# A change to a kernel

A Trainium2 kernel in raw Bass. Each change is traced through the code before it is run; then its result is given, and at the end why.

## The inputs

From the reference program:

~~~python
D_MODEL = 1024
BATCH = 1
SEQ = 256
DEPTH = 1
HEAD_DIM = 64
N_HEADS_MOBA = 8
N_HEADS_SB = 8
MOBA_WIDTH = N_HEADS_MOBA * HEAD_DIM
SB_WIDTH = N_HEADS_SB * HEAD_DIM
N_BRANCHES = 2
IN_WIDTH = 3 * MOBA_WIDTH + 3 * SB_WIDTH + N_BRANCHES * D_MODEL
MOBA_BLOCK = 256
MOBA_TOPK = 3
MOBA_Q_CHUNK = 16
SB_Q_BLOCK = 128
D_FF = 2816
CONV_WIDTH = 3
REL_BUCKETS = 32
REL_MAX_DIST = 128
NORM_EPS = 1e-6
NEG_INF = -1e30
DEPTH_2 = 2
GRID_W = 64
CTX_LEN = 256
EPS = 1e-6
A_WIDTH = D_MODEL // 2
A_CONV_W = 31
B_GROUPS = 4
B_WIDTH = D_MODEL // 2
B_GROUP_DIM = B_WIDTH // B_GROUPS
C_WIDTH = D_MODEL // 2
C_CONV_W = 3
N_Q_HEADS = (D_MODEL // 2) // HEAD_DIM
N_KV_HEADS = max(N_Q_HEADS // 4, 1)
Q_GROUP = N_Q_HEADS // N_KV_HEADS
ATT_WIDTH = N_Q_HEADS * HEAD_DIM
KV_WIDTH = N_KV_HEADS * HEAD_DIM
WINDOW = 128
BLOCK = 128
ROPE_BASE = 10000.0
NEG_INF_2 = -1e30
EVEN_IN = 3 * A_WIDTH + 2 * B_WIDTH
EVEN_MIX = A_WIDTH + B_WIDTH
ODD_MIX = C_WIDTH + ATT_WIDTH
def setup_inputs(seed=0):
    out = dict(first_inputs(seed))
    for name, value in second_inputs(seed + 1).items():
        if name != "x":
            out[name + "_2"] = value
    return out
def setup_inputs(seed=0):
    import zlib
    import numpy as np
    out = dict(_drawn_inputs(seed))
    spreads = {}
    factors = {'b_conv': 4.628,
     'ctx_2': 16.248,
     'c_ctx_2': 7.575,
     'e_norm_2': 8.0,
     'e_b_mod_2': 5.238,
     'e_a_conv_b_2': 8.0,
     'e_a_ln_g_2': 8.0,
     'e_a_ln_b_2': 8.0,
     'e_a_pw_b_2': 8.0,
     'o_norm_2': 7.673,
     'o_b_mod_2': 3.637,
     'o_sink_2': 8.0,
     'final_norm_2': 8.43}
    for name, (base, spread) in spreads.items():
        noise = np.random.default_rng([zlib.crc32(name.encode()), seed]).standard_normal(out[name].shape)
        drawn = base * np.exp(spread * noise) if base else spread * noise
        out[name] = __import__('jax').numpy.asarray(drawn.astype(out[name].dtype))
    for name, factor in factors.items():
        out[name] = (out[name] * factor).astype(out[name].dtype)
    return out
~~~

## The kernel

This version passes the check below. Parts that the changes do not touch are left out, as marked.

~~~python
import numpy as np
from contextlib import ExitStack
import concourse.bass as bass
from concourse import mybir
F32 = mybir.dt.float32
F32R = mybir.dt.float32r
BF16 = mybir.dt.bfloat16
ALU = mybir.AluOpType
ACT = mybir.ActivationFunctionType
AX_X = mybir.AxisListType.X
P = 128
T = 256
D = 1024
KT = D // P
# ... lines 15 to 19 left out
SPL = 3
EPS = 1e-6
NEG = -1e30
# ... lines 23 to 27 left out
LIN_EOUT = LIN_PW + 1
LIN_OIN = LIN_EOUT + 4
LIN_OOUT = LIN_OIN + 13
# ... lines 31 to 36 left out
LIN_OPEN = 1
# ... lines 38 to 49 left out
def stream_order():
# ... lines 51 to 65 left out
    for j in range(LIN_EIN, N_LIN):
        n = 2 if j == LIN_EOUT + 4 else int(j == LIN_EIN + 3 or LIN_EOUT < j < LIN_EOUT + 4 or LIN_OIN + 4 <= j < LIN_OIN + 8)
# ... lines 68 to 87 left out
C0 = {"ident": 0, "ones": 128}
# ... lines 89 to 94 left out
def build(nc, xs_d, cond_d, vec_d, rel_d, w_d, fw_d, c0_d, c1_d, c2_d, c3_d, diff_d, out_d):
    ctx = ExitStack()
    with ctx:
# ... lines 98 to 100 left out
        def sem(name):
            if name not in sems:
                sems[name] = ctx.enter_context(nc.semaphore(name))
            return sems[name]
        raw = sb("raw", [P, RAW, CHUNK])
        w_hi = sb("w_hi", [P, SPL, CHUNK], F32R)
        w_lo = sb("w_lo", [P, SPL, CHUNK], F32R)
# ... lines 108 to 122 left out
        arena = sb("arena", [P, 10496])
        att = sb("att", [P, 7 * 384])
        rstd = sb("rstd", [P, 2 * T])
        psum = ctx.enter_context(nc.psum_tensor("psum", [P, 8, 512], F32))
        bank = [psum[:, i, :] for i in range(4)]
        wide = psum[:, 4:8, :]
        proj = arena[:, 0:6144].rearrange("p (c n) -> p c n", n=512)
        gate = arena[:, 6144:10240]
        cond_ada = gate[:, 3072:4096]
        cond_row, ones_row = arena[0:1, 0:3 * D], arena[0:1, 3 * D:3 * D + P]
# ... lines 133 to 135 left out
        gain_sq = arena[:, 4096:6144].rearrange("p (k n) -> p k n", n=T)
        rstd2 = arena[:, 6144:6400]
# ... lines 138 to 140 left out
        w_first = arena[:, 4096:8192].rearrange("p (j n) -> p j n", n=CHUNK)
# ... lines 142 to 147 left out
        BLOCKS = (slice(0, 128), slice(128, 384))
        def exponents(p):
            return wide[:, 2 * (p % 2):2 * (p % 2) + 2, 0:384]
        mix = arena[:, 0:2048]
        mix2 = arena[:, 2048:3072]
        cv = arena[:, 3072:3584].rearrange("p (t n) -> p t n", n=T)
        cg = arena[:, 3584:4096].rearrange("p (t n) -> p t n", n=T)
        gain_rows = arena[:, 6400:7424].rearrange("p (k n) -> p k n", n=P)
# ... lines 156 to 166 left out
        u_pad = arena[:, 0:4 * 4 * UW].rearrange("p (t s b n) -> p t s b n", t=4, s=2, b=2)
        UDATA = (8, 7)
        b_val = arena[:, 2304:4352].rearrange("p (t n) -> p t n", n=512)
        sgate = arena[:, 4352:8448].rearrange("p (t n) -> p t n", n=512)
        conv = arena[:, 8448:10496].rearrange("p (t n) -> p t n", n=512)
        ln_tmp = arena[:, 0:2048].rearrange("p (t n) -> p t n", n=512)
        glu = arena[:, 4352:5376].rearrange("p (t n) -> p t n", n=512)
        y_b = b_val
        four = [att[:, 512 * n:512 * (n + 1)] for n in range(4)]
        diffs = [att[:, 1024 + 2 * UW * n:1024 + 2 * UW * (n + 1)].rearrange("p (s n) -> p s n", s=2) for n in range(2)]
        tap_sum = att[:, 2304:2364]
        both_taps = [att[:, 1600 + T * n:1600 + T * (n + 1)].rearrange("p (s n) -> p s n", s=2) for n in range(2)]
        q_raw = arena[:, 0:1024]
        q_rot = arena[:, 1024:2048].rearrange("p (t n) -> p t n", n=T)
        k_all = arena[:, 2048:2560]
        k_raw = arena[:, 2560:2816]
        v_tok = arena[:, 3072:3584].rearrange("p (t n) -> p t n", n=P)
        rot_tmp = arena[:, 3584:4608]
# ... lines 185 to 190 stand in the diff
        w_prob = [[att[:, 1024 * n + 512 * b:1024 * n + 512 * (b + 1)] for b in range(2)] for n in range(2)]
        w_pt = [[consts[:, 1024 * n + 512 * b:1024 * n + 512 * (b + 1)] for b in range(2)] for n in range(2)]
        ident16, band16, past16 = mask16[:, 0:P], mask16[:, P:3 * P], mask16[:, P:2 * P]
        def col(name, i):
            return vec[:, bass.ds(VEC[name] + i, 1)]
        def modc(m, t, v=0):
            return modv[:, mod_col(m, t, v):mod_col(m, t, v) + 1]
        def shift_col(base, k, v=0):
            step = 2 if base == ADA_SH_M else 1
            return modc(base + step * (k // 2), k % 2, v)
        def u_rows(t, parity, m, n=T // 2):
            return u_pad[:, t, :, parity, m:m + n]
        def conv_half(t, parity):
            return conv[:, t, T * parity:T * (parity + 1)].rearrange("p (s n) -> p s n", s=2)
        def by_parity(tile, parity):
            return tile.rearrange("p (s n b) -> p b s n", s=2, b=2)[:, parity]
        def halves(b):
            return b[:, 0:T], b[:, T:2 * T]
        def four_of(g, s):
            return four[s + 2 if g == 3 else s]
        def four_bank(g, s):
            return wide[:, s, :] if g % 2 else bank[2 * s]
        def y_b_bank(g):
            return wide[:, 2, :] if g % 2 else bank[1]
# ... lines 215 to 238 left out
        def eout_k(i, t, s):
            return slice(s * T, (s + 1) * T), 2 * i + t
# ... lines 241 to 292 left out
        def _(act):
            me = Steps(act, "act_steps")
            act.dma_start(cond_row, bass.AP(cond_d.tensor, 0, [[0, 1], [1, 3 * D]])).then_inc(sem("cond_loaded"), 16)
            def split(j, slot=None, rslot=None, arrived=None):
                if isinstance(j, int):
                    if j >= N_LIN:
                        return
                    r = RAW_OF_LIN[j]
                    slot, rslot, arrived = j % SPL, r % RAW, 16 * (r // RAW + 1)
                act.wait_ge(sem(f"arrived{rslot}"), arrived)
                if not isinstance(j, int) or j >= SPL:
                    act.wait_ge(sem("lin_done"), LIN_OPEN + j - (SPL - 1))
                if j == AS_LOADED:
                    nc.scalar.copy(w_hi[:, slot, 0:D], raw[:, rslot, 0:D]).then_inc(sem("first_hi_half"), 1)
                    nc.scalar.copy(w_hi[:, slot, D:2 * D], raw[:, rslot, D:2 * D]).then_inc(sem("hi_done"), 1)
                    return
                nc.scalar.copy(w_hi[:, slot, :], raw[:, rslot, :]).then_inc(sem("hi_done"), 1)
# ... lines 310 to 320 left out
            def rstd_of(name):
# ... lines 322 to 326 left out
                nc.scalar.activation(out, out, ACT.Exp, scale=-0.5).then_inc(sem("rstd_ready"), 1)
# ... lines 328 to 356 left out
            for v in range(2):
                act.wait_ge(sem("cond_spread"), 4 + 2 * v)
                nc.scalar.copy(cond[:, v, :], wide[:, 2 * v:2 * v + 2, :].rearrange("p b n -> p (b n)")
# ... lines 360 to 364 left out
            def take_out(j):
                act.wait_ge(sem("lin_done"), LIN_OPEN + j + 1)
# ... lines 367 to 371 left out
            for j in range(1, LIN_GATE):
                split(j + 2)
                if j == 7:
                    act.wait_ge(sem("c0_loaded"), 16)
                    act.wait_ge(sem("c1_loaded"), 16)
                    nc.scalar.copy(ident16, c0[:, C0["ident"]:C0["ident"] + P]).then_inc(sem("mask16_set"), 1)
                    nc.scalar.copy(past16, past).then_inc(sem("mask16_set"), 1)
                take_out(j)
                if j == 2:
                    act.wait_ge(sem("bias_row"), 1)
                    nc.scalar.copy(urow, bank[3][0:8, 0:384]).then_inc(sem("bias_row_out"), 1)
# ... lines 383 to 396 left out
            def transposed_out(p):
# ... lines 398 to 400 left out
                nc.scalar.copy(pt, scores).then_inc(sem("pt_ready"), 1)
# ... lines 402 to 415 left out
            def attention_hi(p):
                act.wait_ge(sem("pv_stick"), p + 1)
                nc.scalar.copy(h_hi[:, p::4, T:2 * T], values.rearrange("p (a n) -> p a n", a=2)).then_inc(sem("att_hi"), 1)
            for h in range(NH):
# ... lines 420 to 434 left out
                act.wait_ge(sem("lin_done"), LIN_OPEN + j + 1)
                nc.scalar.copy(gate[:, 512 * h:512 * (h + 1)], bank[0]).then_inc(sem("gate_evac"), 1)
            act.wait_ge(sem("pv_moba"), 4)
            nc.scalar.copy(h_hi[:, 3, T:2 * T], values[:, 0:T]).then_inc(sem("att_hi"), 1)
            weights_out(3)
            act.wait_ge(sem("gate_evac"), NH)
            for n in range(2):
                if n:
                    split(LIN_BR + 2)
                for two in range(2):
                    g = gate[:, 2048 * two + 1024 * n:2048 * two + 1024 * (n + 1)]
                    nc.scalar.activation(g, g, ACT.Sigmoid).then_inc(sem("gates_ready"), 1)
                    if n == 0 and two == 0:
                        act.wait_ge(sem("pv_stick"), 4)
                        nc.scalar.copy(h_hi[:, 7, T:2 * T], values[:, T:2 * T]).then_inc(sem("att_hi"), 1)
# ... lines 450 to 458 left out
            for n in range(2):
                act.wait_ge(sem("mixed"), n + 1)
                nc.scalar.copy(h_hi[:, 4 * n:4 * n + 4, 0:T],
# ... lines 462 to 479 left out
            def value_part(c):
# ... lines 481 to 485 left out
                act.wait_ge(sem("lin_done"), LIN_OPEN + j + 1)
# ... lines 487 to 489 left out
            def gate_part(c):
                j = ffn_up(c) + 1
                split(j + 2)
                act.wait_ge(sem("lin_done"), LIN_OPEN + j + 1)
                conv_first(1, cg, c)
            def product_hi(c):
# ... lines 496 to 500 left out
                if 0 < c < FF_STEPS - 2:
                    act.wait_ge(sem("lin_done"), LIN_OPEN + ffn_down(c - 1) + 1)
                elif c == FF_STEPS - 1:
                    act.wait_ge(sem("lin_done"), LIN_OPEN + ffn_down(c - 2) + 1)
                nc.scalar.copy(ffn_g(c)[0], cv).then_inc(sem("g_hi_done"), 1)
# ... lines 506 to 526 left out
            nc.scalar.activation(rstd2, rstd2, ACT.Exp, scale=-0.5).then_inc(sem("rstd_ready"), 1)
# ... lines 528 to 534 left out
            nc.scalar.copy(fold[:, :, 0, :], bank[0][:, :].rearrange("p (g n) -> p g n", g=4)).then_inc(sem("fold_ready"), 1)
            nc.scalar.copy(fold[:, :, 1, :], bank[1][:, :].rearrange("p (g n) -> p g n", g=4)).then_inc(sem("fold_ready"), 1)
            def chunk_banks(i):
                b = 2 * (i % 2)
                return wide[:, b:b + 2, :]
            def fourier_evac(g):
                for s in range(2):
# ... lines 542 to 546 left out
                    nc.scalar.copy(four_of(g, s), four_bank(g, s)).then_inc(sem("four_ready"), 1)
            def fourier_out(g):
                act.wait_ge(sem("four_b"), 2 * g + 2)
                nc.scalar.copy(y_b[:, g, :], y_b_bank(g)).then_inc(sem("y_b_raw"), 1)
            for i in range(10):
                split(LIN_EIN + i + 2)
                act.wait_ge(sem("lin_done"), LIN_OPEN + LIN_EIN + i + 1)
                src = chunk_banks(i)
                if i < 4 and i % 2 == 0:
                    for parity in (1, 0):
                        first = UDATA[parity]
                        ins = nc.scalar.copy(u_pad[:, i:i + 2, :, parity, first:first + T // 2].rearrange("p t s n -> p (t s) n"),
# ... lines 559 to 563 left out
                elif i < 6:
                    ins = nc.scalar.copy(b_val[:, 2 * (i - 4):2 * (i - 4) + 2, :], src)
# ... lines 566 to 581 left out
            me.mark(nc.scalar.activation(rstd[:, :], wide[:, 3, :], ACT.Ln, bias=EPS_AP, scale=1.0 / 512))
# ... lines 583 to 586 left out
            for t in range(5):
# ... lines 588 to 592 left out
                if t:
                    act.wait_ge(me.sem, silu_at[t - 1])
                    nc.scalar.copy(h_hi[:, t - 1, :], conv[:, t - 1, :]).then_inc(sem("u_hi"), 1)
# ... lines 596 to 598 left out
            for t in range(4):
                act.wait_ge(sem("y_a"), 2 * t + 2)
                nc.scalar.copy(h_hi[:, 4 + t, :], ln_tmp[:, t, :]).then_inc(sem("y_hi"), 1)
            act.wait_ge(sem("lin_done"), LIN_OPEN + LIN_PW + 1)
            for t in range(4):
                act.wait_ge(sem("y_b"), t + 1)
                nc.scalar.copy(h_hi[:, t, :], y_b[:, t, :]).then_inc(sem("y_hi"), 1)
            act.wait_ge(sem("u_lo"), 4)
            act.dma_start(c3, c3_d).then_inc(sem("c3_loaded"), 16)
            load_ln_exp()
            def odd_square(s, k):
                act.wait_ge(sem("eout_evac"), eout_evacuated(k, s))
                square("odd_ctx" if s else "odd_x", k)
            for i in range(4):
                split(LIN_EOUT + i + 2)
                for k in range(2 * i, 2 * i + 2):
                    for s in range(2 if i < 3 else 1):
                        odd_square(s, k)
            rstd_of("odd_x")
            shift_hi("odd_x")
# ... lines 619 to 639 stand in the diff
                    if p >= 2:
                        act.wait_ge(sem("wpv_done"), p - 1)
                    nc.scalar.copy(w_pt[p % 2][b], bank[2 + b][:, :]).then_inc(sem("wpt_ready"), 1)
            def oin_evac(c):
                act.wait_ge(sem("lin_done"), LIN_OPEN + LIN_OIN + 3 + c + 1)
                src = wide[:, c % 2, :].rearrange("p (t n) -> p t n", n=T)
                if c < 4:
                    ins = nc.scalar.copy(ccx[:, c:c + 2, 1:1 + T], src)
                elif c < 6:
                    ins = nc.scalar.copy(cb[:, 2 * c - 8:2 * c - 6, :], src)
                elif c < 8:
                    ins = nc.scalar.copy(cg_ag[:, 2 * (c - 6):2 * (c - 6) + 2, :], src)
# ... lines 652 to 657 stand in the diff
                split(LIN_OIN + 4 + p + 2)
                act.wait_ge(sem("wneg_max"), p + 1)
                if p >= 2:
                    act.wait_ge(sem("wt_done"), 2 * (p - 1))
                for b in range(2):
                    v = 2 * p + b
                    nc.scalar.activation(w_prob[p % 2][b], bank[b][:, :], ACT.Exp, bias=small[:, 16 + v:17 + v], scale=QK,
                                         accum_out=small[:, 32 + b:33 + b]).then_inc(sem("wexp"), 1)
                nc.scalar.activation(small[:, 34:36], small[:, 38:40], ACT.Exp).then_inc(sem("wexp"), 1)
                if p == W_PAIRS - 1:
                    act.wait_ge(sem("oin_evac"), 6)
                    nc.scalar.activation(cg_ag[:, 0:4, :], cg_ag[:, 0:4, :], ACT.Silu).then_inc(sem("silu_gates"), 1)
                if p:
                    window_pt(p - 1)
                if p + 1 not in (1, 3):
                    oin_evac(p + 1)
            split(LIN_OOUT + 1)
            window_pt(W_PAIRS - 1)
            act.wait_ge(sem("y_c"), 1)
            nc.scalar.copy(h_hi[:, 0:4, T:2 * T], y_c).then_inc(sem("yo_hi"), 1)
            for half in range(2):
                if half:
                    oin_evac(9)
                act.wait_ge(sem("y_d"), half + 1)
                nc.scalar.copy(h_hi[:, 4 + 2 * half:6 + 2 * half, T:2 * T],
                               rot_tmp[:, 512 * half:512 * (half + 1)].rearrange("p (t n) -> p t n", n=T)
# ... lines 684 to 694 left out
        def _(dve):
            me = Steps(dve, "dve_steps")
            def mod(m, rslot, arrived, j, slot, both=None, part=None):
# ... lines 698 to 703 left out
                if not isinstance(j, int) or j >= SPL:
                    dve.wait_ge(sem("lin_done"), LIN_OPEN + j - (SPL - 1))
# ... lines 706 to 728 left out
            def mod_static(m, j, part=None):
                r = RAW_OF_MOD[m]
                mod(m, r % RAW, 16 * (r // RAW + 1), j, j % SPL, part=part)
            def split(j, slot=None, rslot=None, mod_before=None, done=0):
                if isinstance(j, int):
                    if j >= N_LIN:
                        return
                    slot, rslot = j % SPL, RAW_OF_LIN[j] % RAW
                if isinstance(j, int):
                    for mod_before in mods_before(j)[done:]:
                        mod_static(mod_before, j)
                    mod_before = (mods_before(j) or [None])[-1]
                if mod_before is not None:
                    dve.wait_ge(sem("mod_done"), mod_before + 1)
                dve.wait_ge(sem("hi_done"), j + 1 - AS_LOADED)
                nc.vector.tensor_tensor(w_lo[:, slot, :], raw[:, rslot, :], w_hi[:, slot, :].bitcast(F32),
                                        ALU.subtract).then_inc(sem("lo_done"), 1)
# ... lines 746 to 759 left out
            def norm(name, coefs_before, rstd_of=None, ks=range(KT), chunk=None):
# ... lines 761 to 763 left out
                dve.wait_ge(sem("rstd_ready"), n + 1)
# ... lines 765 to 779 left out
                                                       ALU.add, ALU.subtract).then_inc(sem("norm_lo"), 1)
# ... lines 781 to 787 left out
            def first_scaled(p0, p1, done, count):
# ... lines 789 to 795 left out
                dve.wait_ge(sem("rstd_ready"), 1)
# ... lines 797 to 804 left out
                                                   ALU.subtract).then_inc(sem("norm_lo"), 1)
# ... lines 806 to 819 left out
            for n, (hi, lo) in enumerate((("first_hi_half", "first_lo_half"), ("hi_done", "lo_done"))):
                part = slice(D * n, D * (n + 1))
# ... lines 822 to 872 left out
            for i in range(4):
                n, two = i // 2, i % 2
                dve.wait_ge(sem("lin_done"), LIN_OPEN + LIN_BR + i + 1)
                dve.wait_ge(sem("gates_ready"), i + 1)
                src = wide[:, 2 * two:2 * two + 2, :].rearrange("p b n -> p (b n)")
# ... lines 878 to 896 left out
            for i in range(4):
# ... lines 898 to 905 left out
                if i < 3:
                    dve.wait_ge(sem("lin_done"), LIN_OPEN + LIN_OUT + i + 1)
                for t in range(2):
# ... lines 909 to 911 left out
                    if k == 7:
                        dve.wait_ge(sem("lin_done"), LIN_OPEN + LIN_OUT + 4)
# ... lines 914 to 958 left out
            for k in range(KT):
                if k % 2 == 0:
                    if k < 6:
                        dve.wait_ge(sem("down_bank"), k // 2 + 1)
                    else:
                        dve.wait_ge(sem("lin_done"), LIN_OPEN + LIN_EIN)
                nc.vector.scalar_tensor_tensor(xs[:, k, 0:T], wide[:, k // 2, (k % 2) * T:(k % 2 + 1) * T],
# ... lines 966 to 1047 left out
            for pair in ((0, 1), (2,), (3,)):
                for t in pair:
                    if t < 3:
                        dve.wait_ge(sem("pw_tile"), t + 1)
                    else:
                        dve.wait_ge(sem("lin_done"), LIN_OPEN + LIN_PW + 1)
                    for parity in range(2):
                        pw = wide[:, t, T * parity:T * (parity + 1)].rearrange("p (s n) -> p s n", s=2)
# ... lines 1056 to 1070 left out
            def eout_evac(i, t, s):
                c, k = eout_k(i, t, s)
                nc.vector.scalar_tensor_tensor(xs[:, k, c], wide[:, 2 * (i % 2) + t, c], shift_col(E_GT, k, s),
                                               xs[:, k, c], ALU.mult, ALU.add).then_inc(sem("eout_evac"), 1)
            dve.wait_ge(sem("final_scaled"), KT)
            for i in range(4):
                if i == 2:
                    for m in mods_before(LIN_OIN):
                        mod_static(m, LIN_OIN)
                elif i < 2:
                    split(LIN_EOUT + i + 2)
                if i < 3:
                    dve.wait_ge(sem("lin_done"), LIN_OPEN + LIN_EOUT + i + 1)
                    for t in range(2):
                        for s in range(2):
                            eout_evac(i, t, s)
                if i == 2:
                    split(LIN_OIN, done=2)
                    mod_bias(36, 44)
                    coefficients(32, "o_norm", mod_row(O_SC, 0))
                    coefficients(40, "o_norm", mod_row(O_SC, 1))
            for t in range(2):
                dve.wait_ge(sem("eout_x"), t + 1)
                eout_evac(3, t, 0)
            for k in (0, 2, 4):
                dve.wait_ge(sem("sq_odd_ctx"), k + 2)
                nc.vector.tensor_tensor(gain_sq[:, k, :], gain_sq[:, k, :], gain_sq[:, k + 1, :],
                                        ALU.add).then_inc(sem("odd_ctx_added"), 1)
            split(LIN_OIN + 1)
            norm("odd_x", 7)
            dve.wait_ge(sem("lin_done"), LIN_OPEN + LIN_EOUT + 4)
            for t in range(2):
# ... lines 1103 to 1130 stand in the diff
                dve.wait_ge(sem("ws_done"), p + 1)
                for b in range(2):
                    me.mark(nc.vector.reduce_max(small[:, 60 + b:61 + b], bank[b][:, :], AX_X, negate=True))
                me.wait()
                nb = small[:, 16 + 2 * p:18 + 2 * p]
                me.mark(nc.vector.scalar_tensor_tensor(nb, small[:, 60:62], QK, neg_sinks[:, t, :], ALU.mult, ALU.min))
                me.wait()
                if p:
                    dve.wait_ge(sem("wexp"), 3 * p)
                nc.vector.tensor_tensor(small[:, 38:40], nb, sinks[:, t, :], ALU.add).then_inc(sem("wneg_max"), 1)
                split(LIN_OIN + 4 + p + 2)
                if p in (0, 2):
                    c = p + 1
                    dve.wait_ge(sem("lin_done"), LIN_OPEN + LIN_OIN + 3 + c + 1)
                    dve.wait_ge(sem("oin_evac"), c // 2 + 1)
                    dst = ccx[:, c - 1:c + 1, 1:1 + T]
                    nc.vector.tensor_tensor(dst, dst, wide[:, 1, :].rearrange("p (t n) -> p t n", n=T),
                                            ALU.mult).then_inc(sem("ccx_done"), 1)
# ... lines 1149 to 1177 left out
            for half in range(2):
                dve.wait_ge(sem("oin_evac"), 7 + half)
                dve.wait_ge(sem("wpv_done"), 4 if half == 0 else 8)
                yd = rot_tmp[:, 512 * half:512 * (half + 1)]
                nc.vector.tensor_tensor(yd, wide[:, 2 + half, :],
                                        cg_ag[:, 4 + 2 * half:6 + 2 * half, :].rearrange("p t n -> p (t n)"),
                                        ALU.mult).then_inc(sem("y_d"), 1)
                dve.wait_ge(sem("yo_hi"), half + 2)
                nc.vector.tensor_tensor(h_lo[:, 4 + 2 * half:6 + 2 * half, T:2 * T],
                                        yd.rearrange("p (t n) -> p t n", n=T),
                                        h_hi[:, 4 + 2 * half:6 + 2 * half, T:2 * T].bitcast(F32),
# ... lines 1189 to 1198 left out
            for i in range(4):
                if i < 3:
                    dve.wait_ge(sem("lin_done"), LIN_OPEN + LIN_OOUT + i + 1)
                for t in range(2):
# ... lines 1203 to 1205 left out
                    if k == 7:
                        dve.wait_ge(sem("lin_done"), LIN_OPEN + LIN_OOUT + 4)
# ... lines 1208 to 1218 left out
            dve.wait_ge(sem("rstd_ready"), 7)
# ... lines 1220 to 1224 left out
        def _(pe):
            mm = nc.tensor.matmul
            ident, ones = c0[:, 0:P], c0[:, P:2 * P]
            def triple(out, w, x, start, stop, skip=False):
                for n, (a, b) in enumerate(((0, 0), (0, 1), (1, 0))):
                    last = mm(out, w[a], x[b], start=start and n == 0, stop=stop and n == 2, skip_group_check=skip)
                return last
            def whl(slot, a, n):
                return w_hi[:, slot, a:a + n], w_lo[:, slot, a:a + n]
            def hhl(k, a, n):
                return h_hi[:, k, a:a + n], h_lo[:, k, a:a + n]
            def features(j, slot, outs, a, n, order=None, ready=None):
                pe.wait_ge(sem("lo_done"), j + 1 - AS_LOADED)
                order = order or [(k, k) for k in range(KT)]
                for m in range(2):
                    for i, (k, hk) in enumerate(order):
                        if ready and m == 0:
                            ready(hk)
                        last = triple(outs[m], whl(slot, 256 * k + P * m, P), hhl(hk, a, n), i == 0, i == KT - 1)
                last.then_inc(sem("lin_done"), 1)
            def tokens(j, slot, outs, a):
                pe.wait_ge(sem("lo_done"), j + 1 - AS_LOADED)
                for m in range(2):
                    for k in range(KT):
                        last = triple(outs[m], hhl(k, a + P * m, P), whl(slot, 256 * k, 256), k == 0, k == KT - 1)
                last.then_inc(sem("lin_done"), 1)
            def sum_squares(name, ks=range(KT)):
                n, s = NORMS[name][:2]
                for k in ks:
                    pe.wait_ge(sem(f"sq_{name}"), k + 1)
                    last = mm(bank[2 + s][:, s * T:(s + 1) * T], ones, square_tmp(name)[:, k, :], start=(k == 0), stop=(k == KT - 1))
                    if n == 0 and k == 0:
                        last.then_inc(sem("lin_done"), LIN_OPEN)
                    if k == KT - 1:
                        last.then_inc(sem("sumsq"), 1)
            def staggered(j, first, second, ready):
                pe.wait_ge(sem("lo_done"), j + 2 - AS_LOADED)
                for k in range(KT):
                    ready(k)
                    for n, outs in ((0, first), (1, second[:1])):
                        for m, out in enumerate(outs):
                            last = triple(out, whl((j + n) % SPL, 256 * k + P * m, P), hhl(k, 0, T), k == 0 and m == 0,
                                          k == KT - 1, skip=True)
                            if k == KT - 1 and n == 0 and m == 1:
                                last.then_inc(sem("lin_done"), 1)
                for k in range(KT):
                    last = triple(second[1], whl((j + 1) % SPL, 256 * k + P, P), hhl(k, 0, T), k == 0, k == KT - 1)
                last.then_inc(sem("lin_done"), 1)
            def tile_ready(name):
                return lambda k: pe.wait_ge(sem("norm_lo"), TILE_AT[name, k])
            pe.wait_ge(sem("cond_loaded"), 16)
            pe.wait_ge(sem("ones_row_set"), 1)
            def spread(n):
                mm(bank[n] if n < 2 else wide[:, n - 2, :], ones_row, cond_row[:, 512 * n:512 * (n + 1)], start=True,
# ... lines 1279 to 1282 left out
            for n in range(14):
                mm(bank[3], zeros[:, 0:P], zeros[:, :], start=True, stop=True)
# ... lines 1285 to 1291 left out
            mm(bank[3][0:8, 0:384], rel[:, :], onehot, start=True, stop=True).then_inc(sem("bias_row"), 1)
            def first_chunks(j, ks):
                for k in ks:
                    pe.wait_ge(sem("first_tile"), k + 1)
                    for m in range(2):
                        a = 256 * k + P * m
                        last = mm(halves(bank[j])[m], w_first[:, j, a:a + P], h_first[:, k, :],
                                  start=(k == 0 and m == 0), stop=(k == KT - 1), skip_group_check=True)
                if k == KT - 1:
                    last.then_inc(sem("lin_done"), 1)
# ... lines 1302 to 1308 left out
            for m in range(2):
                for k in range(KT):
# ... lines 1311 to 1316 left out
                    last = triple(halves(bank[0])[m], whl(AS_LOADED, 256 * k + P * m, P), hhl(k, 0, T), k == 0, k == KT - 1)
            last.then_inc(sem("lin_done"), 1)
            for j in range(AS_LOADED + 1, LIN_GATE):
                pe.wait_ge(sem("proj_evac"), j - 1)
                if j % 6 < 4:
                    features(j, j % SPL, halves(bank[j % 2]), 0, T)
                else:
                    tokens(j, j % SPL, halves(bank[j % 2]), 0)
# ... lines 1325 to 1332 left out
            def moba_scores(p):
                if p:
                    pe.wait_ge(sem("pt_ready"), p)
                for block, rows, keys in ((BLOCKS[0], (0, 128), (0, 128)), (BLOCKS[1], (128, 256), (0, 256))):
                    for b in range(2):
                        mm(scores[:, b, block], q_of(2 * p + b, 0, *rows), k_of(2 * p + b, 0, *keys), start=block is BLOCKS[0],
                           stop=False, skip_group_check=True)
                for b in range(2):
                    h = 2 * p + b
                    pe.wait_ge(sem(f"trev_loaded{h % TREV}"), 16 * (h // TREV + 1))
                    mm(scores[:, b, BLOCKS[0]], anti, trev[:, h % TREV, 128:256], start=False, stop=False, skip_group_check=True)
                    last = mm(scores[:, b, BLOCKS[1]], anti, trev[:, h % TREV, :], start=False, stop=True, skip_group_check=True)
                last.then_inc(sem("scores_done"), 1)
            def stick_scores(p):
# ... lines 1347 to 1349 left out
                for keys, queries, out in ((0, 0, slice(0, 256)), (128, 128, slice(256, 384))):
                    for b in range(2):
                        mm(z[:, b, out], k_of(2 * p + b, 1, keys, keys + 128), q_of(2 * p + b, 1, queries, 256), start=keys == 0,
                           stop=False, skip_group_check=True)
                for b in range(2):
                    for c in (0, 256):
                        last = mm(z[:, b, c:c + P], ident16, past16, start=False, stop=True, skip_group_check=True)
                last.then_inc(sem("z_done"), 1)
            def transposed_probs(p):
                pe.wait_ge(sem("prob_ready"), 4 * p + 4)
                for b in range(2):
                    for c in range(3):
                        last = nc.tensor.transpose(scores[:, b, P * c:P * (c + 1)], prob[:, b, P * c:P * (c + 1)], ident)
                last.then_inc(sem("pt_done"), 1)
            def stick_exponents(p):
                pe.wait_ge(sem("soft_ready"), p + 1)
                z = exponents(p)
                for b in range(2):
                    mm(z[:, b, 0:256], tri, soft[:, b, 0:256], start=False, stop=True, skip_group_check=True)
                    mm(z[:, b, 256:384], tri, soft[:, b, 256:384], start=False, stop=True, skip_group_check=True)
                for b in range(2):
                    last = mm(z[:, b, 128:256], rest, soft[:, b, 256:384], start=False, stop=True, skip_group_check=True)
                last.then_inc(sem("e_done"), 1)
            def weighted_values(p, branch):
# ... lines 1374 to 1378 left out
                for out, m, part in ((slice(c, c + T), 0, slice(0, T)), (slice(c + P, c + T), 1, slice(T, T + P))):
                    for b in range(2):
                        last = mm(values[HD * b:HD * (b + 1), out], v_of(2 * p + b, branch, m), w[:, b, part], start=m == 0,
# ... lines 1382 to 1385 left out
            pe.wait_ge(sem("mask16_set"), 2)
            for h in range(NH):
# ... lines 1388 to 1401 left out
                features(j, j % SPL, halves(bank[0]), 0, T)
            weighted_values(3, 0)
            stick_exponents(3)
            for i in range(4):
# ... lines 1406 to 1410 left out
                for m in range(4):
                    if i == 0 and m == 3:
                        weighted_values(3, 1)
                    out = wide[:, 2 * (i % 2) + m // 2, (m % 2) * T:(m % 2 + 1) * T]
                    for k in range(4):
                        last = triple(out, whl(j % SPL, 512 * k + P * m, P), hhl(4 * (i % 2) + k, T, T), k == 0, k == 3)
                last.then_inc(sem("lin_done"), 1)
            pe.wait_ge(sem("gate_evac"), 8)
            for half in range(2):
                pe.wait_ge(sem("mixed_lo"), half + 1)
                for i in range(2):
                    j = LIN_OUT + i
                    if not half:
                        pe.wait_ge(sem("lo_done"), j + 1 - AS_LOADED)
                    for m in range(2):
                        for k in range(4 * half, 4 * half + 4):
                            last = triple(halves(bank[i])[m], whl(j % SPL, 256 * k + P * m, P), hhl(k, 0, T),
                                          m == 0 and k == 0, k == KT - 1, skip=True)
                    if half:
                        last.then_inc(sem("lin_done"), 1)
            for i in (2, 3):
                j = LIN_OUT + i
                pe.wait_ge(sem("out_evac"), 2 * (i - 1))
                if i == 2:
                    features(j, j % SPL, halves(bank[0]), 0, T)
# ... lines 1436 to 1438 left out
                for m in range(2):
                    if m:
                        pe.wait_ge(sem("out_evac"), 6)
                    for k in range(KT):
                        last = triple(bank[1 - m][:, 0:T], whl(j % SPL, 256 * k + P * m, P), hhl(k, 0, T), k == 0, k == KT - 1)
                    last.then_inc(sem("lin_done" if m else "out_half"), 1)
# ... lines 1445 to 1449 left out
            for b in range(4):
                mm(wide[:, b, :], zeros[:, 0:P], zeros[:, :], start=True, stop=False, skip_group_check=True)
            def down(j, slot, c):
# ... lines 1453 to 1455 left out
                for k in range(2):
                    for m in range(KT):
                        last = triple(wide[:, m // 2, (m % 2) * T:(m % 2 + 1) * T], whl(slot, 1024 * k + P * m, P),
                                      (hi[:, k, :], lo[:, k, :]), False, True, skip=True)
                last.then_inc(sem("lin_done"), 1)
            staggered(LIN_FFN, halves(bank[2]), halves(bank[1]), tile_ready("ffn"))
            def up(c):
# ... lines 1463 to 1465 left out
                features(j, j % SPL, halves(bank[0]), 0, T)
                pe.wait_ge(sem("gate_conv"), c)
                features(j + 1, (j + 1) % SPL, halves(bank[1]), 0, T)
            for c in range(1, FF_STEPS):
                up(c)
                if c < FF_STEPS - 2:
                    down(ffn_down(c - 1), ffn_down(c - 1) % SPL, c - 1)
            for c in (FF_STEPS - 3, FF_STEPS - 2):
                down(ffn_down(c), ffn_down(c) % SPL, c)
# ... lines 1475 to 1477 left out
            for m in range(KT):
                for k in range(2):
                    last = triple(wide[:, m // 2, (m % 2) * T:(m % 2 + 1) * T], whl(j % SPL, 1024 * k + P * m, P),
# ... lines 1481 to 1483 left out
                for k in {5: (0, 1), 7: range(2, KT)}.get(m, ()):
                    pe.wait_ge(sem("gain_rows"), KT)
                    pe.wait_ge(sem("sq_even_x"), k + 1)
                    last = mm(bank[3][:, 0:T], gain_rows[:, k, :], gain_sq[:, k, :], start=(k == 0), stop=(k == KT - 1))
            last.then_inc(sem("sumsq"), 1)
            for k in range(KT):
                last = mm(bank[2][:, 0:T], ones, gain_sq[:, k, :], start=(k == 0), stop=(k == KT - 1))
            last.then_inc(sem("final_sum"), 1)
            pe.wait_ge(sem("c2_loaded"), 48)
            mm(bank[0][:, :], dft_d[:, 0:P], fw, start=True, stop=True)
            mm(bank[1][:, :], dft_d[:, P:2 * P], fw, start=True, stop=True).then_inc(sem("fold_done"), 1)
            def fourier_a(g):
# ... lines 1496 to 1502 left out
                for s in range(2):
                    for lt in range(2):
                        last = mm(four_bank(g, s)[:, lt * T:(lt + 1) * T], b_val[:, g, s * T + lt * P:s * T + (lt + 1) * P],
                                  fold[:, g, :, :].rearrange("p c n -> p (c n)"), start=True, stop=True)
                    last.then_inc(sem("four_a"), 1)
            def fourier_b(g, rows=range(2)):
# ... lines 1509 to 1512 left out
                for s in rows:
                    pe.wait_ge(sem("four_ready"), 2 * g + s + 1)
                    for q, (part, table) in enumerate(((0, cos_l), (1, sin_l))):
                        for lt in range(2):
                            last = mm(y_b_bank(g)[:, s * T:(s + 1) * T],
# ... lines 1518 to 1520 left out
            def ein_part(i, k, s, n):
                for m in range(2):
                    last = triple(wide[:, 2 * (i % 2) + m, s * T:(s + 1) * T], whl((LIN_EIN + i) % SPL, 256 * k + P * m, P),
                                  hhl(k, s * T, T), n == 0, n == KT - 1)
# ... lines 1525 to 1535 left out
                last.then_inc(sem("lin_done"), 1)
            for i in range(2, 10):
# ... lines 1538 to 1540 left out
                features(j, j % SPL, (wide[:, b, :], wide[:, b + 1, :]), 0, 2 * T)
            def ln_sum(t):
                pe.wait_ge(sem("conv_tap"), 32 * (t // 2 + 1) + 31 * (t + 1))
                last = mm(bank[3][:, :], ones, conv[:, t, :], start=(t == 0), stop=(t == 3))
# ... lines 1545 to 1556 left out
            for t in range(4):
                pe.wait_ge(sem("ln_squares"), t + 1)
                last = mm(wide[:, 3, :], ones, ln_tmp[:, t, :], start=(t == 0), stop=(t == 3))
# ... lines 1560 to 1563 left out
            for tiles in ((0, 1), (2,), (3,)):
                if tiles == (2,):
                    pe.wait_ge(sem("y_b_raw"), 4)
                for k in range(4):
                    if tiles == (0, 1):
                        pe.wait_ge(sem("u_lo"), k + 1)
                    for m in tiles:
                        last = triple(wide[:, m, :], whl(LIN_PW % SPL, 512 * k + P * m, P), hhl(k, 0, 2 * T), k == 0, k == 3)
# ... lines 1572 to 1574 left out
            for i in range(3):
# ... lines 1576 to 1579 left out
                features(j, j % SPL, (wide[:, b, :], wide[:, b + 1, :]), 0, 2 * T, order,
                         None if i else lambda hk: pe.wait_ge(sem("y_lo"), (hk + 4) % KT + 1))
            j = LIN_EOUT + 3
            pe.wait_ge(sem("lo_done"), j + 1 - AS_LOADED)
            pe.wait_ge(sem("eout_evac"), 8)
            for s in range(2):
                for m in range(2):
                    if s:
                        pe.wait_ge(sem("eout_evac"), 13 + m)
                    for n, (k, hk) in enumerate(order):
                        last = triple(wide[:, 2 + m, s * T:(s + 1) * T], whl(j % SPL, 256 * k + P * m, P),
                                      hhl(hk, s * T, T), n == 0, n == KT - 1)
                    last.then_inc(sem("eout_x" if s == 0 else "lin_done" if m else "eout_ctx"), 1)
                    if s == 0 and m == 0:
                        sum_squares("odd_x", range(6))
                    if s == 1 and m == 0:
                        sum_squares("odd_x", (6, 7))
                        pe.wait_ge(sem("odd_ctx_added"), 3)
                        sum_squares("odd_ctx", (0, 2, 4))
            pe.wait_ge(sem("eout_evac"), 12)
            staggered(LIN_OIN, halves(wide[:, 0, :]), halves(wide[:, 1, :]), tile_ready("odd_x"))
            sum_squares("odd_ctx", (6, 7))
# ... lines 1602 to 1623 stand in the diff
                    pe.wait_ge(sem("lo_done"), j + 1 - AS_LOADED)
                    n = c - 2
                    if n >= 0:
                        if n < 4 and n % 2:
                            pe.wait_ge(sem("ccx_done"), n // 2 + 1)
                        else:
                            pe.wait_ge(sem("oin_evac"), n // 2 + 1 if n < 4 else n - 1)
                for k in range(KT):
                    last = triple(wide[:, c % 2, m * T:(m + 1) * T], whl(j % SPL, 256 * k + P * m, P), hhl(k, 0, T),
# ... lines 1633 to 1640 stand in the diff
            def window_scores(p):
                t, qt = p // 2, p % 2
                if p:
                    pe.wait_ge(sem("wexp"), 3 * p - 1)
                q = slice(qt * P, (qt + 1) * P)
                keys = slice(P, 2 * P) if qt == 0 else slice(0, P)
                for half in range(2):
                    c = slice(T * half, T * (half + 1))
                    for b in range(2):
                        r = slice(HD * b, HD * (b + 1))
                        mm(bank[b][:, c], q_rot[r, t, q], k_all[r, c], start=(half == 0), stop=False, skip_group_check=True)
                for b in range(2):
                    last = mm(bank[b][:, keys], ident16, band16[:, q], start=False, stop=True, skip_group_check=True)
                last.then_inc(sem("ws_done"), 1)
            def window_transposes(p):
                for b in range(2):
                    pe.wait_ge(sem("wprob_ready"), 2 * p + b + 1)
                    if p:
                        pe.wait_ge(sem("wpt_ready"), 2 * (p - 1) + b + 1)
                    for k in range(4):
                        last = nc.tensor.transpose(bank[2 + b][:, k * P:(k + 1) * P],
                                                   w_prob[p % 2][b][:, k * P:(k + 1) * P], ident)
                    last.then_inc(sem("wt_done"), 1)
            def window_values(p):
                t, qt = p // 2, p % 2
                pe.wait_ge(sem("wpt_ready"), 2 * p + 2)
                c = slice((t % 2) * T + qt * P, (t % 2) * T + (qt + 1) * P)
                for k in range(4):
                    for b in range(2):
                        r = slice(HD * b, HD * (b + 1))
                        last = mm(wide[r, 2 + t // 2, c], v_tok[:, k, r], w_pt[p % 2][b][:, k * P:(k + 1) * P],
                                  start=(k == 0), stop=(k == 3))
                last.then_inc(sem("wpv_done"), 1)
            for p in range(W_PAIRS):
                window_scores(p)
                for m in range(2):
                    odd_part(p + 1, m)
# ... lines 1678 to 1683 left out
            for m in range(2):
                odd_part(W_PAIRS + 1, m)
            window_values(W_PAIRS - 1)
            def oout_half(i, half, m, first):
                j = LIN_OOUT + i
                for k in range(4 * half, 4 * half + 4):
                    if i == 0 and m == 0 and k >= 4 and k % 2 == 0:
                        pe.wait_ge(sem("yo_lo"), k // 2)
                    last = triple(halves(bank[i % 2])[m], whl(j % SPL, 256 * k + P * m, P), hhl(k, T, T),
# ... lines 1693 to 1702 left out
                last.then_inc(sem("lin_done"), 1)
            pe.wait_ge(sem("oout_evac"), 2)
            features(LIN_OOUT + 2, (LIN_OOUT + 2) % SPL, halves(bank[0]), T, T)
# ... lines 1706 to 1708 left out
            for m in range(2):
                if m:
                    pe.wait_ge(sem("oout_evac"), 6)
                for k in range(KT):
                    last = triple(bank[1 - m][:, 0:T], whl(j % SPL, 256 * k + P * m, P), hhl(k, T, T), k == 0, k == KT - 1)
                last.then_inc(sem("lin_done" if m else "oout_half"), 1)
            pe.wait_ge(sem("last_added"), 5)
            sum_squares("last", (0, 6, 7))
def shape_constants():
# ... lines 1718 to 1749 left out
    swap = (np.arange(P)[:, None] == partner[None, :]).astype(f)
    band = np.concatenate([np.where(j <= i, 0.0, 8 * NEG), np.where(j >= i, 0.0, 8 * NEG)], 1)
    c2 = np.concatenate([cos_l, sin_l, np.cos(ang), np.sin(ang)], 1).astype(f)
    c3 = np.concatenate([np.cos(a), np.sin(a) * sign, swap, band], 1).astype(f)
# ... lines 1754 to 1841 left out
~~~

## The check

Each version is built for the chip and then run in the instruction-level simulator with its race detector on. The run must end, and the outputs must be finite and agree with the reference within bounds. A version can fail by a data race, a semaphore race, a deadlock, NaN or inf, wrong values, a read of memory that it has not written, or a refusal by the build. The simulator fills memory that was never written with NaN and refuses most reads of bytes that still belong to an earlier tile.

## Change 1, to the kernel above

~~~diff
--- before.py
+++ after.py
@@ -185,6 +185,7 @@
         ccx = arena[:, 4608:4608 + 4 * 258].rearrange("p (t n) -> p t n", n=258)
         cb = arena[:, 5696:6720].rearrange("p (t n) -> p t n", n=T)
         cg_ag = arena[:, 6720:8768].rearrange("p (t n) -> p t n", n=T)
+        v_feat = arena[:, 8768:9280]
         y_c = arena[:, 0:1024].rearrange("p (t n) -> p t n", n=T)
         c3 = arena[:, 9472:9472 + N_C3]
         rope_cos, rope_sin, swap, band = c3[:, 0:256], c3[:, 256:512], c3[:, 512:640], c3[:, 640:896]
@@ -619,21 +620,21 @@
             split(LIN_OIN + 2)
             odd_square(1, 6)
             odd_square(1, 7)
+            act.wait_ge(sem("c3_loaded"), 16)
+            nc.scalar.copy(band16, band).then_inc(sem("mask16_set"), 1)
+            for i in range(2):
+                act.wait_ge(sem("lin_done"), LIN_OPEN + LIN_OIN + i + 1)
+                nc.scalar.copy(q_raw[:, 512 * i:512 * (i + 1)], wide[:, i, :]).then_inc(sem("q_raw"), 1)
             rstd_of("odd_ctx")
             shift_hi("odd_ctx")
-            for i in range(3):
-                j = LIN_OIN + i
-                if i:
-                    split(j + 2)
-                act.wait_ge(sem("lin_done"), LIN_OPEN + j + 1)
-                if i < 2:
-                    nc.scalar.copy(q_raw[:, 512 * i:512 * (i + 1)], wide[:, i, :]).then_inc(sem("q_raw"), 1)
-                else:
-                    nc.scalar.copy(k_raw, wide[:, 2, 0:T]).then_inc(sem("q_raw"), 1)
-                    nc.scalar.copy(k_all[:, T:2 * T], wide[:, 2, T:2 * T]).then_inc(sem("kv_evac"), 1)
-                    nc.scalar.copy(v_tok, wide[:, 3, :].rearrange("p (t n) -> p t n", n=P)).then_inc(sem("kv_evac"), 1)
-            act.wait_ge(sem("c3_loaded"), 16)
-            nc.scalar.copy(band16, band).then_inc(sem("mask16_set"), 1)
+            act.wait_ge(sem("k_done"), 1)
+            nc.scalar.copy(k_raw, wide[:, 2, 0:T]).then_inc(sem("q_raw"), 1)
+            split(LIN_OIN + 3)
+            act.wait_ge(sem("k_done"), 2)
+            nc.scalar.copy(k_all[:, T:2 * T], wide[:, 2, T:2 * T]).then_inc(sem("kv_evac"), 1)
+            split(LIN_OIN + 4)
+            act.wait_ge(sem("lin_done"), LIN_OPEN + LIN_OIN + 3)
+            nc.scalar.copy(v_feat, wide[:, 3, :]).then_inc(sem("v_feat"), 1)
             def window_pt(p):
                 for b in range(2):
                     act.wait_ge(sem("wt_done"), 2 * p + b + 1)
@@ -652,6 +653,8 @@
                 else:
                     ins = nc.scalar.activation(cg_ag[:, 2 * (c - 6):2 * (c - 6) + 2, :], src, ACT.Silu)
                 ins.then_inc(sem("oin_evac"), 1)
+            act.wait_ge(sem("v_turned"), 1)
+            nc.scalar.copy(v_tok, wide[:, 3, :].rearrange("p (t n) -> p t n", n=P)).then_inc(sem("kv_evac"), 1)
             split(LIN_OIN + 3 + 2)
             oin_evac(0)
             for p in range(W_PAIRS):
@@ -1103,28 +1106,31 @@
                 eout_evac(3, t, 1)
             split(LIN_OIN + 2)
             norm("odd_ctx", 7)
-            for i in (1, 2):
-                split(LIN_OIN + i + 2)
             neg_sink = small[:, 8:16]
             me.mark(nc.vector.tensor_scalar(neg_sink, vec[:, VEC["sink"]:VEC["sink"] + 8], -1.0, None, ALU.mult))
             me.mark(nc.vector.memset(ccx[:, :, 0:1], 0.0))
             me.mark(nc.vector.memset(ccx[:, :, T + 1:T + 2], 0.0))
-            dve.wait_ge(sem("q_raw"), 3)
+            dve.wait_ge(sem("q_raw"), 2)
             dve.wait_ge(sem("rot_done"), 1)
             for half in range(2):
+                if half:
+                    split(LIN_OIN + 3)
                 for n in range(2):
                     a = slice(512 * half + T * n, 512 * half + T * (n + 1))
                     me.mark(nc.vector.tensor_tensor(rot_tmp[:, a], bank[half][:, T * n:T * (n + 1)], rope_sin, ALU.mult))
                     me.mark(nc.vector.tensor_tensor(q_raw[:, a], q_raw[:, a], rope_cos, ALU.mult))
             me.wait()
             nc.vector.tensor_tensor(q_rot.rearrange("p t n -> p (t n)"), q_raw, rot_tmp, ALU.add).then_inc(sem("roped"), 1)
+            dve.wait_ge(sem("q_raw"), 3)
             me.mark(nc.vector.tensor_tensor(k_raw, k_raw, rope_cos, ALU.mult))
+            dve.wait_ge(sem("rot_done"), 2)
             dve.wait_ge(sem("roped"), 1)
             me.mark(nc.vector.tensor_tensor(rot_tmp[:, 0:T], bank[2][:, 0:T], rope_sin, ALU.mult))
             me.wait()
             nc.vector.tensor_tensor(k_all[:, 0:T], k_raw, rot_tmp[:, 0:T], ALU.add).then_inc(sem("roped"), 1)
             sinks = vec[:, VEC["sink"]:VEC["sink"] + 8].rearrange("p (b t) -> p t b", b=2)
             neg_sinks = neg_sink.rearrange("p (b t) -> p t b", b=2)
+            split(LIN_OIN + 4)
             split(LIN_OIN + 3 + 2)
             for p in range(W_PAIRS):
                 t = p // 2
@@ -1602,22 +1608,30 @@
             j = LIN_OIN + 2
             pe.wait_ge(sem("lo_done"), j + 1 - AS_LOADED)
             pe.wait_ge(sem("eout_evac"), 16)
-            for s in range(2):
+            def keys_values(s, m):
                 for k in range(KT):
-                    if s:
+                    if s and m == 0:
                         tile_ready("odd_ctx")(k)
-                    triple(wide[:, 2, s * T:(s + 1) * T], whl(j % SPL, 256 * k, P), hhl(k, s * T, T), k == 0, k == KT - 1)
-                for tt in range(2 * s, 2 * s + 2):
-                    for k in range(KT):
-                        last = triple(wide[:, 3, tt * P:(tt + 1) * P], hhl(k, tt * P, P), whl(j % SPL, 256 * k + P, P),
-                                      k == 0, k == KT - 1)
-            last.then_inc(sem("lin_done"), 1)
+                    last = triple(wide[:, 2 + m, s * T:(s + 1) * T], whl(j % SPL, 256 * k + P * m, P), hhl(k, s * T, T),
+                                  k == 0, k == KT - 1)
+                return last
+            keys_values(0, 0).then_inc(sem("k_done"), 1)
+            pe.wait_ge(sem("q_raw"), 2)
+            pe.wait_ge(sem("c3_loaded"), 16)
+            mm(bank[0][:, :], swap, q_raw[:, 0:512], start=True, stop=True)
+            mm(bank[1][:, :], swap, q_raw[:, 512:1024], start=True, stop=True).then_inc(sem("rot_done"), 1)
+            keys_values(0, 1)
+            keys_values(1, 0).then_inc(sem("k_done"), 1)
+            keys_values(1, 1).then_inc(sem("lin_done"), 1)
             pe.wait_ge(sem("q_raw"), 3)
             pe.wait_ge(sem("rstd_ready"), 6)
-            pe.wait_ge(sem("c3_loaded"), 16)
-            mm(bank[0][:, :], swap, q_raw[:, 0:512], start=True, stop=True)
-            mm(bank[1][:, :], swap, q_raw[:, 512:1024], start=True, stop=True)
             mm(bank[2][:, 0:T], swap, k_raw, start=True, stop=True).then_inc(sem("rot_done"), 1)
+            def turn_values():
+                pe.wait_ge(sem("v_feat"), 1)
+                for tt in range(4):
+                    c = slice(tt * P, (tt + 1) * P)
+                    last = nc.tensor.transpose(wide[:, 3, c], v_feat[:, c], ident)
+                last.then_inc(sem("v_turned"), 1)
             def odd_part(c, m):
                 j = LIN_OIN + 3 + c
                 if m == 0:
@@ -1633,8 +1647,9 @@
                                   k == 0, k == KT - 1)
                 if m:
                     last.then_inc(sem("lin_done"), 1)
-            for m in range(2):
-                odd_part(0, m)
+            odd_part(0, 0)
+            turn_values()
+            odd_part(0, 1)
             pe.wait_ge(sem("roped"), 2)
             pe.wait_ge(sem("kv_evac"), 2)
             pe.wait_ge(sem("mask16_set"), 3)
~~~

### Trace

1. Hunks in order.
 - Names: adds `v_feat = arena[:, 8768:9280]`.
 - ACT: `band16` and both `q_raw` copies move ahead of `rstd_of("odd_ctx")`. Then come `k_raw` from `wide[:, 2, 0:T]` after `k_done` 1, `k_all[:, T:2T]` from `wide[:, 2, T:2T]` after `k_done` 2, and `v_feat` from `wide[:, 3, :]` after `lin_done`. Splits OIN+3 and OIN+4 sit between them.
 - ACT: `v_tok` is copied from bank `wide` 3 after `v_turned`.
 - DVE: splits OIN+3 and OIN+4 move. The `q_raw` wait becomes 2 then 3, and `rot_done` 1 then 2.
 - PE: `keys_values(s, m)` writes `wide[:, 2 + m, s*T:(s+1)*T]`. Query rotations into `bank[0]` and `bank[1]` come between parts. `turn_values` makes four transposes into `wide[:, 3]`.
 - PE: `turn_values` goes between the halves of `odd_part(0)`.

2. `v_feat` bytes. `cg_ag` ends at 8768 and `c3` starts at 9472, so 8768:9280 touches neither. It overlaps `conv` tiles 0 (8448:8960) and 1 (8960:9472). Their last printed readers are the `u_hi` copies on ACT and the subtraction that raises `u_lo`. ACT passed `act.wait_ge(sem("u_lo"), 4)` before starting the `c3` load. The new write is closed by that line, as far as printed lines show.

3. `band16` moved earlier. It reads `c3` after `c3_loaded` 16. `past16` in the same bytes was read by `stick_scores`, whose results were consumed long before. The count still reaches 3 for `mask16_set`. The placement of `mask16` is in a left-out line.

4. `q_raw` copies. `wide` 0 is complete at `lin_done` OPEN+OIN+1 and `wide` 1 at OPEN+OIN+2, both from `staggered`. While ACT reads 0, PE may write 1 (`second[1]`), then `bank[3]` for the squares, then `wide` 2. These are different banks from each one being read.

5. Rotations. The matmuls into `bank[0]` and `bank[1]` wait for `q_raw` 2 and `c3_loaded` 16. ACT needs only `lin_done` OPEN+OIN+2 to give `q_raw` 2, and that precedes `keys_values` on PE, so there is no cycle. DVE reads the banks after `rot_done` 1. The `k_raw` rotation into `bank[2]` keeps `q_raw` 3 and `rstd_ready` 6.

6. `wide` bank 2 (PSUM bank 6). Can PE write it while ACT reads it? PE order:
 - `keys_values(0, 0).then_inc(sem("k_done"), 1)` finishes `wide[:, 2, 0:256]`.
 - the rotations follow.
 - `keys_values(0, 1)` writes `wide[:, 3, 0:256]`.
 - `keys_values(1, 0)` writes `wide[:, 2, 256:512]` on all 128 partitions, so every quadrant of the bank is written.
 ACT order: `q_raw` copies, `rstd_of("odd_ctx")`, `shift_hi("odd_ctx")`, `act.wait_ge(sem("k_done"), 1)`, then `nc.scalar.copy(k_raw, wide[:, 2, 0:T])`, which raises `q_raw` to 3.

7. What orders the copy against `keys_values(1, 0)`? PE's wait before the rotations is `q_raw` 2, met by the two query copies. Within `keys_values(1, 0)` the waits are `tile_ready("odd_ctx")(k)`, on `norm_lo`. DVE produces `norm_lo` from the high parts that ACT writes up to `shift_hi`, and the key copy stands after `shift_hi` on ACT. These waits therefore cover only ACT work before the copy. `pe.wait_ge(sem("q_raw"), 3)` appears only after `keys_values(1, 1)`. In the other direction, `k_done` 1 says nothing about the second half. Nothing orders the pair.

8. Timing. For k=0, PE needs only the first normalised tile. It issues its triple into `wide[:, 2, 256:512]` and proceeds to k=7. ACT leaves `shift_hi` when its last tile is handed over, which is before DVE raises the last `norm_lo`, and goes straight to the 256-column copy. The k=7 triple, and probably earlier ones, land around that copy.

9. Do disjoint columns excuse it? The Trainium skill's page on PSUM says a TensorE write and a ScalarE read in one bank and quadrant collide even at disjoint columns, and that guards must go by bank × quadrant. The kernel's own EOUT code follows this: before writing the second column half of `wide[:, 2 + m]`, PE executes `pe.wait_ge(sem("eout_evac"), 13 + m)`, so DVE has read the first half. The old OIN+2 code copied banks 2 and 3 only after the final `lin_done`. The new one loses that separation for bank 2.

10. Second key copy. `k_done` 2 comes after `wide[:, 2, T:2T]` is finished. PE then writes `wide` 3 only, and the next matmul users are `window_values`, behind `kv_evac` 2. This read is ordered.

11. Values. `v_feat` is read from `wide` 3 after `lin_done` OPEN+OIN+3, which follows `keys_values(1, 1)`. `turn_values` waits `v_feat` 1 before overwriting `wide` 3. Transposes are F32 to F32 with `ident` as elsewhere. `v_tok` waits `v_turned`, and `window_values` is behind `kv_evac` 2.

12. Deadlock check. `odd_part(0, 0)` needs `lo_done` for OIN+3. DVE's split of it follows `rot_done` 1 and needs ACT's split OIN+3, which needs `k_done` 1 for the preceding copy and `lin_done` OPEN+OIN+1; both come earlier on PE. ACT's split OIN+4 needs `lin_done` OPEN+OIN+2. `v_turned` needs `odd_part(0, 0)` and `v_feat`, neither of which depends on ACT's later split OIN+5. DVE's `roped` 2 needs `rot_done` 2, issued before `odd_part(0, 0)`. No cycle shows.

13. DVE buffers. `rot_tmp` 3584:4608 overlaps `gain_sq` columns 4096:4608. The squares are summed by PE before `rot_done` 1, so the DVE write follows. `rot_tmp[:, 0:T]` is reused after `roped` 1.

14. Weighing. Values, slots and counts hold up. The unordered pair of step 7 exists on every schedule: ACT's read of `wide[:, 2, 0:T]` against PE's writes of `wide[:, 2, T:2T]`. The forecast is a PSUM bank conflict reported as a data race there, with a small remaining chance that the detector compares bytes only.

Verdict before the run: it fails with a data race (chance of passing: 8 in 100).

### Result

The version failed with a data race.

~~~text
PsumBankConflict: PSUM bank conflict (core 0): Activation READ(psum) and the earlier PE WRITE(psum) both use PSUM bank 6, partitions 0-31, and nothing orders them: the earlier instruction is PE instruction #4167 and engine Activation is only synchronized with PE instructions through #4128.
Prior Instruction I-7685 :  PE Matmult wait:S[norm_lo]>=45 out=[dt.float32@psum_set+3328:[[4096, 128], [1, 256]]] in=[dt.float32r@h_hi_set+2304:[[4096, 128], [1, 256]], dt.float32r@w_hi_set+1024:[[6144, 128], [1, 128]]] start_tensor_calc=False stop_tensor_calc=False tile_size=(128, 128) tile_position=(0, 0) 
Current Instruction I-1283 : ACT TensorCopy wait:S[k_done]>=1 out=[dt.float32@arena_set+2560:[[10496, 128], [1, 256]]] in=[dt.float32@psum_set+3072:[[4096, 128], [1, 256]]]  update:S[q_raw]++1
~~~

## Trying a fix

Step 7: PE #4167 (`norm_lo` 45, 3328) is `keys_values(1, 0)`; ACT I-1283 (3072) copies `k_raw`; bank 6. PE needs `q_raw` 3 first, keeping ACT's order. Likewise, DVE multiplies `k_raw` in place before `rot_done` 2, while PE's rotation may read it; that wait moves up.

~~~diff
--- before.py
+++ after.py
@@ -1123,6 +1123,6 @@
             nc.vector.tensor_tensor(q_rot.rearrange("p t n -> p (t n)"), q_raw, rot_tmp, ALU.add).then_inc(sem("roped"), 1)
             dve.wait_ge(sem("q_raw"), 3)
+            dve.wait_ge(sem("rot_done"), 2)
             me.mark(nc.vector.tensor_tensor(k_raw, k_raw, rope_cos, ALU.mult))
-            dve.wait_ge(sem("rot_done"), 2)
             dve.wait_ge(sem("roped"), 1)
             me.mark(nc.vector.tensor_tensor(rot_tmp[:, 0:T], bank[2][:, 0:T], rope_sin, ALU.mult))
@@ -1622,7 +1622,7 @@
             mm(bank[1][:, :], swap, q_raw[:, 512:1024], start=True, stop=True).then_inc(sem("rot_done"), 1)
             keys_values(0, 1)
+            pe.wait_ge(sem("q_raw"), 3)
             keys_values(1, 0).then_inc(sem("k_done"), 1)
             keys_values(1, 1).then_inc(sem("lin_done"), 1)
-            pe.wait_ge(sem("q_raw"), 3)
             pe.wait_ge(sem("rstd_ready"), 6)
             mm(bank[2][:, 0:T], swap, k_raw, start=True, stop=True).then_inc(sem("rot_done"), 1)
~~~

With `q_raw` 3 ahead of `keys_values(1, 0)`, the key copy ends before the second half of bank 6 is written; the copy itself needs only `k_done` 1 and work earlier on PE, so no cycle shows. With `rot_done` 2 ahead of the product, the rotation has read `k_raw` before it changes. No count changes. The remaining risk is a hidden overlap, for instance of `v_feat`, with users in left-out lines. Chance of passing: 87 in 100.

The patched version passed the check.

The run confirms that the reported bank conflict is gone and that the added order does not deadlock. It was not run on a chip, and neither hunk was tested alone, so the `k_raw` hunk rests on the code. The patch cures the fault, but `keys_values(1, 0)` can no longer start during `shift_hi("odd_ctx")`. The forecast's "the copy itself needs only `k_done` 1 and work earlier on PE" is false in "only": ACT also waits for `c3_loaded` 16 first, on a load that it started itself before, and the body of `shift_hi` is left out.

## Why change 1 failed

The deciding rule, in the message and the Trainium skill's page on PSUM, is that TensorE and ScalarE may not use one bank and quadrant at once, whatever the columns. Before the change ACT waited for the whole chunk's `lin_done`, and DVE changed `k_raw` only after the one `rot_done`, which followed all three rotations.

On a chip an overlap raises an error and can corrupt the read, by that page. No chip run is shown.

The trace in hindsight. The forecast was right. Steps 6, 7 and 9 decided it: same bank, no ordering wait, disjoint columns no excuse.

Step 14 is false in "Values, slots and counts hold up". DVE multiplied `k_raw` in place after `q_raw` 3 and waited for `rot_done` 2 only afterwards, while PE's `mm(bank[2][:, 0:T], swap, k_raw, ...)` was free to read it. That second race, missed in steps 5, 12 and 13, is not named in the message; the patched version waits for `rot_done` 2 first.

Step 5 is false in "ACT needs only `lin_done` OPEN+OIN+2": ACT now waits for `c3_loaded` 16 before the query copies. ACT started that load itself earlier, so the wait closes no cycle. Step 2 is false in counting the subtraction that raises `u_lo` among the printed readers, since it stands in left-out lines. Step 10's "`wide` 3 only" passes over PE's writes to `bank[2]` and `wide[:, 0]`; these are other banks, so its conclusion stands.

Step 8 leaned on the left-out body of `shift_hi` and named the k=7 triple and probably earlier ones; the reported matmul, k=4, is one of the earlier ones. The result settles step 14's doubt: the checker compares PSUM banks too, not bytes only.

To carry over. When a late whole-bank evacuation is split into earlier partial reads, check that each read is ordered against later matmuls into the same PSUM bank and 32-partition quadrant, whatever their columns. Also check that an in-place update of a matmul operand still waits for that matmul after its semaphore is split.
